# A change to a kernel

A Trainium2 kernel in raw Bass. Each change is traced through the code before it is run; then its result is given, and at the end why.

## The inputs

From the reference program:

~~~python
D_MODEL = 1024
BATCH = 1
SEQ = 512
DEPTH = 1
RET_HEADS = 4
RET_DK = 64
RET_DV = 128
RET_CHUNK = 128
DSA_HEADS = 8
DSA_KV_HEADS = 2
DSA_HD = 64
IDX_HEADS = 8
IDX_HD = 64
TOPK_MAX = 256
Q_BLOCK = 128
N_EXPERTS = 32
TOP_K = 4
D_EXPERT = D_MODEL
SWIGLU_LIMIT = 7.0
SWIGLU_ALPHA = 1.702
MOE_BLOCK = 128
EPS = 1e-6
RET_W = RET_HEADS * RET_DV
DSA_W = DSA_HEADS * DSA_HD
MIX_W = RET_W + DSA_W
IN_SPLITS = (RET_HEADS * RET_DK,
             RET_HEADS * RET_DK,
             RET_W,
             RET_W,
             DSA_HEADS * DSA_HD,
             DSA_KV_HEADS * DSA_HD,
             DSA_KV_HEADS * DSA_HD,
             IDX_HEADS * IDX_HD,
             IDX_HD,
             IDX_HEADS)
IN_COLS = sum(IN_SPLITS)
kernel_name = 'hybrid_retention_dsa_moe_layer'
_drawn_inputs = setup_inputs
def setup_inputs(seed: int = 0) -> dict:
    key = jax.random.key(seed)
    ks = jax.random.split(key, 16)
    f32 = jnp.float32
    def nrm(k, shape, scale):
        return jax.random.normal(k, shape, f32) * scale
    return {
        'x': nrm(ks[0], (BATCH, SEQ, D_MODEL), 1.0),
        'c': nrm(ks[1], (BATCH, D_MODEL), 1.0),
        'ada_w': nrm(ks[2], (DEPTH, D_MODEL, 6 * D_MODEL), 0.5 * D_MODEL ** -0.5),
        'ada_b': nrm(ks[3], (DEPTH, 6 * D_MODEL), 0.02),
        'norm1_g': 1.0 + nrm(ks[4], (DEPTH, D_MODEL), 0.02),
        'w_in': nrm(ks[5], (DEPTH, D_MODEL, IN_COLS), D_MODEL ** -0.5),
        'mix_scale': 1.0 + nrm(ks[6], (DEPTH, MIX_W), 0.02),
        'w_o': nrm(ks[7], (DEPTH, MIX_W, D_MODEL), MIX_W ** -0.5),
        'norm2_g': 1.0 + nrm(ks[8], (DEPTH, D_MODEL), 0.02),
        'router_w': nrm(ks[9], (DEPTH, D_MODEL, N_EXPERTS), D_MODEL ** -0.5),
        'router_b': nrm(ks[10], (DEPTH, N_EXPERTS), 0.01),
        'w_gu': nrm(ks[11], (DEPTH, N_EXPERTS, D_MODEL, 2 * D_EXPERT), D_MODEL ** -0.5),
        'b_gu': nrm(ks[12], (DEPTH, N_EXPERTS, 2 * D_EXPERT), 0.01),
        'w_down': nrm(ks[13], (DEPTH, N_EXPERTS, D_EXPERT, D_MODEL), D_EXPERT ** -0.5),
        'b_down': nrm(ks[14], (DEPTH, N_EXPERTS, D_MODEL), 0.01),
        'final_g': 1.0 + nrm(ks[15], (D_MODEL,), 0.02),
    }
def setup_inputs(seed=0):
    import zlib
    import numpy as np
    out = dict(_drawn_inputs(seed))
    spreads = {}
    factors = {'norm1_g': 3.105,
     'mix_scale': 6.937,
     'norm2_g': 11.527,
     'router_b': 21.462,
     'b_gu': 43.538,
     'b_down': 180.167,
     'final_g': 22.802}
    for name, (base, spread) in spreads.items():
        noise = np.random.default_rng([zlib.crc32(name.encode()), seed]).standard_normal(out[name].shape)
        drawn = base * np.exp(spread * noise) if base else spread * noise
        out[name] = __import__('jax').numpy.asarray(drawn.astype(out[name].dtype))
    for name, factor in factors.items():
        out[name] = (out[name] * factor).astype(out[name].dtype)
    return out
~~~

## The kernel

This version passes the check below. Parts that the changes do not touch are left out, as marked.

~~~python
import math
from contextlib import ExitStack
import numpy as np
import concourse.bass as bass
from concourse import mybir
ALU = mybir.AluOpType
ACT = mybir.ActivationFunctionType
AX = mybir.AxisListType
F32 = mybir.dt.float32
F32R = mybir.dt.float32r
BF16 = mybir.dt.bfloat16
I32 = mybir.dt.int32
U32 = mybir.dt.uint32
P = 128
D = 1024
S = 512
T = S // P
KD = D // P
EPS = 1e-6
RH, RDV = 4, 128
# ... lines 21 to 23 left out
E = 32
K = 4
# ... lines 26 to 37 left out
SLOT = 2048
SLOTS = 6
SEQUENCE = "A" * 8 + "WWWBBBWBWBBW" + "BWBBW" * 2 + "BBWBWB" + "OOOO"
LOAD_A, LOAD_W, LOAD_B, LOAD_O = [[n for n, m in enumerate(SEQUENCE) if m == which] for which in "AWBO"]
# ... lines 42 to 46 left out
AHEAD = 4
# ... lines 48 to 59 left out
A_M0 = A_RK + 2
A_RV = A_M0 + 1
# ... lines 62 to 78 stand in the diff
          w_gu, b_gu, w_down, b_down, final_g, out):
    x = x.rearrange("b s d -> (b s) d")
# ... lines 81 to 88 left out
    with ctx:
        def sb(name, shape, dt=F32):
            return ctx.enter_context(nc.sbuf_tensor(name, shape, dt))
        def sem(name):
            return ctx.enter_context(nc.semaphore(name))
# ... lines 94 to 99 stand in the diff
        area_at = nc.sbuf_base - 4 * AREA
        def view(at, *dims):
            n = int(np.prod(dims))
            assert at + n <= AREA, (at, dims)
            v = area[:, at:at + n]
            if len(dims) == 2:
                v = v.rearrange("p (a b) -> p a b", a=dims[0])
            if len(dims) == 3:
                v = v.rearrange("p (a b c) -> p a b c", a=dims[0], b=dims[1])
            return v
# ... lines 110 to 131 left out
        SC_AT = [None, 0, 256, 640]
        work = view(17824, 512)
        decay = view(15136, RH, S)
# ... lines 135 to 142 stand in the diff
        isl = view(5632, 2 * K, P)
        xg = view(16384, D)
        xgT = view(4608, KD, P)
        uc = view(11264, D)
        ys = view(12288, D)
        sg = view(13312, D)
        act = view(17408, D)
        g2_row = view(9216, D)
        fg_row = view(10240, D)
        b_raw = view(11264, 3 * D)
        b_part = view(14336, 3 * D // 2).bitcast(BF16)[0:96, :]
        ident = sb("ident", [P, P])
# ... lines 155 to 158 left out
        after = dist[:, P:2 * P]
# ... lines 160 to 165 left out
        vecT = sb("vecT", [P, 72])
# ... lines 167 to 170 left out
        modB = sb("modB", [P, 16])
        a1 = sb("a1", [P, KD])
        a2 = sb("a2", [P, KD])
        ss = sb("ss", [P, 16])
        rt = sb("rt", [P, 16])
        ri = sb("ri", [P, 16])
# ... lines 177 to 181 left out
        rb = sb("rb", [P, E])
# ... lines 183 to 196 left out
        sidx = sb("sidx", [P, 1], U32)
        with ExitStack() as projecting:
# ... lines 199 to 213 stand in the diff
        x_hi = sb("x_hi", [P, KD, P], F32R)
        x_lo = sb("x_lo", [P, KD, P], F32R)
# ... lines 216 to 229 left out
        landed = [sem(f"landed{i}") for i in range(SLOTS)]
        raw_in = [sem(f"raw_in{i}") for i in range(SLOTS)]
        hi_ready, lo_ready, chunk_used = sem("hi_ready"), sem("lo_ready"), sem("chunk_used")
        xhi_ready, xlo_ready = sem("xhi_ready"), sem("xlo_ready")
        ada_used = sem("ada_used")
# ... lines 235 to 241 stand in the diff
        csig_ready = sem("csig_ready")
# ... lines 243 to 246 left out
        affine_ready = sem("affine_ready")
# ... lines 248 to 255 left out
        scales_ready = sem("scales_ready")
# ... lines 257 to 263 stand in the diff
        places_ready, places_used = sem("places_ready"), sem("places_used")
# ... lines 265 to 267 left out
        tables_ready, bias_in, bias_ready = sem("tables_ready"), sem("bias_in"), sem("bias_ready")
# ... lines 269 to 281 left out
        def slot(n):
            s = n % SLOTS
            return ring[:, s * SLOT:(s + 1) * SLOT]
# ... lines 285 to 298 left out
        def half_done(h):
# ... lines 300 to 303 left out
            if h < 20:
                return dve_full, D_RG + T
            return act_full, A_RV + T * ((h - 20) // 2 + 1)
        def abank(j):
            return bank[j % 3]
# ... lines 309 to 314 stand in the diff
                self.i, self.n0 = i, CHUNKS * i
            def at(self, c):
                return self.n0 + c
            def raw_slot(self, c):
                return (c + 4) % SLOTS
            def landed(self, c):
                s = self.raw_slot(c)
                return raw_in[s], 16 * ((self.n0 + c + 4) // SLOTS + (1 if s >= 4 else 0))
        class Later:
# ... lines 324 to 327 left out
            def raw_slot(self, c):
                return c % SLOTS
# ... lines 330 to 335 stand in the diff
        def half_cols(n):
            return slice((n % 2) * 512, (n % 2) * 512 + 512)
        block = ctx.enter_context(nc.Block())
        @block.sync
        def _(sp):
            sp.dma_start(cs[:], c.rearrange("o (p k) -> p (o k)", p=P)).then_inc(small_in, 16)
            sp.dma_start(vec_in[0:48, :], ada_b.rearrange("o (j p) -> (o j) p", p=P)).then_inc(small_in, 16)
            sp.dma_start(vec_in[48:56, :], norm1_g.rearrange("o (j p) -> (o j) p", p=P)).then_inc(small_in, 16)
            sp.dma_start(vec_in[56:64, :], norm2_g.rearrange("o (j p) -> (o j) p", p=P)).then_inc(small_in, 16)
            sp.dma_start(vec_in[64:72, :], mix_scale.rearrange("o (j p) -> (o j) p", p=P)).then_inc(small_in, 16)
            for t in range(T):
                sp.dma_start(xs[:, t, :], x[t * P:(t + 1) * P, :]).then_inc(x_in[t], 16)
            def load(n, dst, src):
                sp.dma_start(dst, src).then_inc(landed[n % SLOTS], 16)
# ... lines 350 to 353 left out
            def slot_free(n):
                which = SEQUENCE[n]
                if which == "A":
                    sp.wait_ge(ada_used, LOAD_A.index(n) + 1)
                elif which == "B":
                    sp.wait_ge(rest_used, LOAD_B.index(n) + 1)
                elif which == "W":
                    sp.wait_ge(w_lo_ready, 2 * LOAD_W.index(n) + 2)
            def w_in_load(i, n):
                if i == 0:
                    d = wcols(n, 136)
                    sp.dma_start(d[:, :, 0:64], win[:, :, 2816:2880]).then_inc(key_in, 16)
                    sp.dma_start(d[:, :, 64:128], win[:, :, 2816:2880]).then_inc(key_in, 16)
                    load(n, d[:, :, 128:136], win[:, :, 2880:2888])
                elif i in (4, 5):
                    d = wcols(n)
                    for a in range(2):
                        for b in range(2):
# ... lines 372 to 374 left out
                            if (a, b) == (1, 1):
                                q.then_inc(landed[n % SLOTS], 16)
# ... lines 377 to 395 left out
            def gu_chunk(period, c, e):
                s = period.raw_slot(c)
                sp.dma_start(raw(s), w_gu[e, c * P:(c + 1) * P, :]).then_inc(raw_in[s], 16)
            def down_chunk(period, c, q, e):
                s = period.raw_slot(c)
                src = w_down[e, 2 * q * P:(2 * q + 2) * P, :].rearrange("(p k) n -> p k n", k=2)
                sp.dma_start(raw(s).rearrange("p (k n) -> p k n", k=2), src).then_inc(raw_in[s], 16)
            def raw_free(period, c):
                sp.wait_ge(lo_ready, period.at(c) - (SLOTS - 1))
            def opening(i, e):
                period = Opening(i)
# ... lines 407 to 416 stand in the diff
            def steady(i, e, e_before):
# ... lines 418 to 433 left out
            sp.wait_ge(tables_ready, 1)
# ... lines 435 to 444 left out
            sp.wait_ge(all_scattered, 1)
            for t in range(T):
                sp.dma_start(xs[:, t, :], sum_dram[t * P:(t + 1) * P, :]).then_inc(y_in[t], 16)
            for n in range(2 * T):
                t, cols = n // 2, half_cols(n)
                sp.wait_ge(out_ready, n + 1)
                sp.dma_start(out[t * P:(t + 1) * P, cols], xs[:, t, cols]).then_inc(out_done, 16)
            sp.wait_ge(out_done, 16 * 2 * T)
        @block.gpsimd
        def _(pool):
            steps = [0]
            def done(ins):
                steps[0] += 1
                ins.then_inc(pool_step, 1)
                pool.wait_ge(pool_step, steps[0])
# ... lines 460 to 490 left out
            pool.wait_ge(dve_taken, D_RG + T)
# ... lines 492 to 506 left out
                               g_vals[32 * g:32 * g + 1, :]).then_inc(g_stored, 16)
# ... lines 508 to 521 stand in the diff
                pool.wait_ge(xn2_ready, t + 1)
                pool.dma_start(xn2_dram[t * P:(t + 1) * P, :], xn2[:, t, :]).then_inc(xn2_stored, 16)
# ... lines 524 to 529 stand in the diff
            last_sum = pool.to_reg(S + P - 1)
            def gather():
                pool.indirect_dma_start(out=xg, out_offset=None, in_=xn2_dram,
                                        in_offset=bass.IndirectOffsetOnAxis(ap=gidx[:, 0:1], axis=0),
                                        bounds_check=last_token, oob_is_err=False).then_inc(gathered, 16)
            def choose_bias(sel, at, ready):
                pool.tensor_copy(sel[:], hot96[:, at].broadcast_to((96, P))).then_inc(ready, 1)
# ... lines 537 to 604 left out
        def _(a):
            steps = [0]
            def done(ins):
                steps[0] += 1
                ins.then_inc(act_step, 1)
                a.wait_ge(act_step, steps[0])
            def copy(dst, src, scale=1.0):
                return nc.scalar.activation(dst, src, ACT.Copy, scale=scale)
            def affine(dst, src, scale, bias):
                return nc.scalar.activation(dst, src, ACT.Identity, scale=scale, bias=bias)
# ... lines 615 to 685 left out
            def rows_out_of_bank(half):
                a.wait_ge(rest_used, KD * (half + 1))
                copy(mrow[:, half, :], bank[7][:]).then_inc(mrow_ready, 1)
            def turned_rows(half):
                j = (A_M0, A_M1)[half]
                src = abank(j).rearrange("p (j g r) -> p g j r", j=4, r=32)[:, 2 - 2 * half:4 - 2 * half, :, 0]
# ... lines 692 to 699 left out
            def sigmoid_rg(t):
                a.wait_ge(dve_full, D_RG + t + 1)
                nc.scalar.activation(rsig[:, t, :], dbank(D_RG + t)[:], ACT.Sigmoid).then_inc(rgsig_ready, 1)
            a.wait_ge(decay_raw, 1)
            for h in range(RH):
                nc.scalar.activation(decay[:, h, :], decay[:, RH - 1, :], ACT.Exp,
# ... lines 706 to 708 left out
            for c in range(2):
# ... lines 710 to 716 stand in the diff
                    done(nc.scalar.activation(sq[:, 0:P], b[:, n * P:(n + 1) * P], ACT.Square,
                                              accum_out=ss[:, n * RH + h:n * RH + h + 1]))
                copy(ro[:, :, h, :], b[:].rearrange("p (t e) -> p t e", t=T)).then_inc(ro_taken, 1)
# ... lines 720 to 728 left out
            def turned(i):
                q, t = divmod(i, T)
                a.wait_ge(turned_full, 2 * i + 1)
                if q >= 2:
                    a.wait_ge(values_full, q - 1)
# ... lines 734 to 736 left out
                copy(prT[:, 2 * (q % 2) + 1, 0:t + 1, t * P:(t + 1) * P],
                     bank[5][:, 0:(t + 1) * P].rearrange("p (m n) -> p m n", n=P)).then_inc(turned_odd, 1)
            def values_out(half):
# ... lines 740 to 752 stand in the diff
                    for k in range(RH):
                        retention_out(k)
                if TURN_LAG <= i < STEPS + TURN_LAG:
                    turned(i - TURN_LAG)
# ... lines 757 to 790 stand in the diff
                    a.wait_ge(xt_full, i * 2 + (half + 1))
                    for q in range(4):
                        k = 4 * half + q
                        last = affine(xgT[:, k, :], bank[6 + half][:, q * P:(q + 1) * P], a2[:, k:k + 1],
                                      modB[:, k:k + 1])
                    last.then_inc(xt_taken, 1)
                    a.wait_ge(xt_taken, i * 2 + (half + 1))
                    copy(x_hi[:, 4 * half:4 * half + 4, :], xgT[:, 4 * half:4 * half + 4, :]).then_inc(xhi_ready, 1)
# ... lines 799 to 806 left out
            first = 0
# ... lines 808 to 826 left out
            a.wait_ge(*half_done(W_HALVES - 1))
# ... lines 828 to 837 left out
            first = None
# ... lines 839 to 853 left out
        def _(pe):
            def free(j):
                if j >= 3:
                    pe.wait_ge(act_taken, j - 2)
            def dfree(j):
                if j >= 3 and j != D_RG + T - 1:
                    pe.wait_ge(dve_taken, j - 2)
            def have(n):
                pe.wait_ge(landed[n % SLOTS], 16 * (n // SLOTS + 1))
# ... lines 863 to 902 left out
            def exact(o, left_hi, left_lo, right_hi, right_lo, first, last):
                pe.matmul(o, left_hi, right_hi, start=first, stop=False)
                pe.matmul(o, left_hi, right_lo, start=False, stop=False)
                return pe.matmul(o, left_lo, right_hi, start=False, stop=last)
# ... lines 907 to 952 left out
            def by_token(o, h, t):
                pair, rows = slice(h % AHEAD, h % AHEAD + 2), slice(t * P, (t + 1) * P)
# ... lines 955 to 978 left out
            def ret_scores(h):
                lo = HD * (h % 2)
                for m in range(T):
                    j = D_RS + h * T + m
                    dfree(j)
                    pe.matmul(dbank(j)[:, 0:RS_W[m]], rkT[lo:lo + HD, h // 2, m * P:(m + 1) * P],
                              rqT[lo:lo + HD, h // 2, m * P:S], start=True, stop=True).then_inc(dve_full, 1)
            def ret_rows(h):
# ... lines 987 to 989 left out
                pe.wait_ge(dve_taken, D_RS + h * T + T)
# ... lines 991 to 1014 left out
            def turn_probs(i):
                t = i % T
                for b, taken in enumerate((turned_even, turned_odd)):
# ... lines 1018 to 1020 left out
                    for m in range(t + 1):
                        mm = pe.transpose(bank[4 + b][:, m * P:(m + 1) * P], pr[:, i % 4, b, m * P:(m + 1) * P],
                                          ident[:])
                    mm.then_inc(turned_full, 1)
            def values(q):
# ... lines 1026 to 1032 stand in the diff
                        mm = pe.matmul(bank[6 + b][at:at + HD, m * P:S], av[:, m, b * HD:(b + 1) * HD],
                                       prT[:, 2 * (q % 2) + b, m, m * P:S], start=(m == 0), stop=(m == T - 1))
# ... lines 1035 to 1041 stand in the diff
            pe.wait_ge(act_taken, A_RV + 2 * T)
            pe.wait_ge(ro_taken, RH)
            pe.wait_ge(dve_taken, D_RS + T * RH)
            for i in range(STEPS + VALUE_LAG):
                if i < STEPS:
                    logits(i)
                if i == STEPS:
                    pe.wait_ge(logits_taken, 2 * STEPS)
                    pe.wait_ge(ret_ready, T * RH)
                    for k in range(RH):
                        turn_retention(k)
                if TURN_LAG <= i < STEPS + TURN_LAG:
# ... lines 1054 to 1091 stand in the diff
                pe.wait_ge(hot_ready, t + 1)
                j = D_[f"c{t}"]
                dfree(j)
                for u in range(t + 1):
                    mm = pe.matmul(dbank(j)[:, 0:E], after if u == t else ones[:], hot32[:, u, :],
                                   start=(u == 0), stop=(u == t))
                mm.then_inc(dve_full, 1)
            def places(t):
                pe.wait_ge(places_ready, t + 1)
                for k in range(K):
                    n = (t % 2) * K + k
                    mm = pe.matmul(bank[7][:, 0:P], isl[:, n, :], isq[:, n, :], start=(t == 0 and k == 0),
# ... lines 1104 to 1109 stand in the diff
            turn_rows(0)
            mixed(2, 0)
# ... lines 1112 to 1130 left out
            pe.transpose(bank[1][:, 0:P], tabT, ident[:]).then_inc(table_full, 1)
# ... lines 1132 to 1150 left out
            def gate_up(period):
# ... lines 1152 to 1160 left out
                for c in range(GU):
                    pe.wait_ge(lo_ready, period.at(c) + 1)
                    for b in range(4):
                        cols = slice(b * 512, b * 512 + 512)
# ... lines 1165 to 1169 left out
            def down(period, c0):
# ... lines 1171 to 1178 left out
                for n in range(DN):
                    c = c0 + n
                    pe.wait_ge(lo_ready, period.at(c) + 1)
                    for k in range(2):
                        kk = 2 * n + k
                        for q in range(2):
                            cols = slice(k * D + q * 512, k * D + q * 512 + 512)
# ... lines 1186 to 1232 left out
        def _(v):
            steps = [0]
            def done(ins):
                steps[0] += 1
                ins.then_inc(dve_step, 1)
                v.wait_ge(dve_step, steps[0])
            tt, ts, stt = nc.vector.tensor_tensor, nc.vector.tensor_scalar, nc.vector.scalar_tensor_tensor
# ... lines 1240 to 1271 left out
            for n in range(3 * IH):
# ... lines 1273 to 1276 left out
                stt(out=o, in0=rel[:, n % 3, 0:w], scalar=iw[:, t, h:h + 1],
                    in1=future[:, S - w:S] if h == 0 else o, op0=ALU.mult, op1=ALU.add).then_inc(rel_added, 1)
                v.wait_ge(rel_added, n + 1)
            def lo(period, c):
                v.wait_ge(hi_ready, period.at(c) + 1)
                tt(e_lo[c % PARTS][:], raw(period.raw_slot(c)), e_hi[:, c % PARTS, :].bitcast(F32),
                   ALU.subtract).then_inc(lo_ready, 1)
            def x_rest(i):
                for half in range(2):
                    v.wait_ge(xhi_ready, i * 2 + (half + 1))
                    at = slice(4 * half, 4 * half + 4)
                    tt(x_lo[:, at, :], xgT[:, at, :], x_hi[:, at, :].bitcast(F32), ALU.subtract).then_inc(xlo_ready, 1)
            def act_rest(i):
                for half in range(2):
                    v.wait_ge(ahi_ready, i * 2 + (half - 1))
                    at = slice(4 * half, 4 * half + 4)
                    tt(act_lo[:, at, :], bank[6 + half].rearrange("p (k n) -> p k n", k=4),
                       act_hi[:, at, :].bitcast(F32), ALU.subtract).then_inc(alo_ready, 1)
# ... lines 1295 to 1312 left out
            for t in range(T):
                v.wait_ge(rgsig_ready, t + 1)
                tt(rgs[:, t, :], dbank(D_RG + t)[:], rsig[:, t, :], ALU.mult).then_inc(dve_taken, 1)
            def gate_rows():
                v.wait_ge(g_bias_in, 64)
                v.wait_ge(mrow_ready, 3)
# ... lines 1319 to 1326 stand in the diff
                    v.wait_ge(ro_full, h - 1)
                for m in range(T):
                    j = D_RS + h * T + m
                    v.wait_ge(dve_full, j + 1)
                    tt(rs[:, h % 2, RS_AT[m]:RS_AT[m] + RS_W[m]], dbank(j)[:, 0:RS_W[m]],
                       decay[:, h, 0:RS_W[m]], ALU.mult).then_inc(dve_taken, 1)
# ... lines 1333 to 1344 left out
            def normalised(i):
# ... lines 1346 to 1349 left out
                for b in range(2):
                    p = pr[:, i % 4, b, 0:w]
                    ts(p, p, pinv[:, i % 4, b:b + 1], None, ALU.mult).then_inc(norm_ready, 1)
            v.wait_ge(act_taken, A_M1 + 1)
            done(tt(modB[:], modB[:], vecT[:, 24:40], ALU.add))
# ... lines 1355 to 1360 stand in the diff
                    biased(i)
                if i == RET_FROM:
                    v.wait_ge(ro_summed, 1)
                    done(nc.vector.reciprocal(ri[:], rt[:]))
                for r in range(2 * (i - RET_FROM), 2 * (i - RET_FROM) + 2):
                    if 0 <= r < T * RH:
                        o = rgs[:, r // RH, (r % RH) * P:(r % RH + 1) * P]
                        stt(out=o, in0=ro[:, r // RH, r % RH, :], scalar=ri[:, r:r + 1], in1=o,
# ... lines 1369 to 1374 stand in the diff
                o = xs[:, t, q * 512:(q + 1) * 512]
                v.wait_ge(dve_full, j + 1)
                tt(tmp, dbank(j)[:], g_row[:, q * 512:(q + 1) * 512], ALU.mult).then_inc(dve_taken, 1)
                v.wait_ge(dve_taken, j + 1)
                tt(o, o, tmp, ALU.add).then_inc(x2_ready, 1)
                v.wait_ge(x2_ready, 2 * t + q + 1)
            def inverse(t):
                v.wait_ge(rms_root, 2 + t)
                nc.vector.reciprocal(ri[:, t:t + 1], rt[:, t:t + 1]).then_inc(rms_inv, 1)
# ... lines 1384 to 1390 stand in the diff
                done(nc.vector.tensor_copy(idxf[:, t * K:(t + 1) * K], idx8[:, t, 0:K]))
                o = hot[:, t * K:(t + 1) * K, :]
                done(tt(o, iota_p[:, 0:E].unsqueeze(1).broadcast_to((P, K, E)),
                        idxf[:, t * K:(t + 1) * K].unsqueeze(2).broadcast_to((P, K, E)), ALU.is_equal))
                nc.vector.tensor_reduce(hot32[:, t, :], o.rearrange("p k e -> p e k"), AX.X,
                                        ALU.add).then_inc(hot_ready, 1)
            def place(t):
                c4 = slice(t * K, (t + 1) * K)
                j = D_[f"c{t}"]
                v.wait_ge(dve_full, j + 1)
                tt(hotC, hot[:, c4, :], dbank(j)[:, 0:E].unsqueeze(1).broadcast_to((P, K, E)),
                   ALU.mult).then_inc(dve_taken, 1)
                v.wait_ge(dve_taken, j + 1)
# ... lines 1404 to 1414 left out
                at = (t % 2) * K
                tt(isq[:, at:at + K, :], iota_p.unsqueeze(1).broadcast_to((P, K, P)),
                   blk[:, c4].unsqueeze(2).broadcast_to((P, K, P)), ALU.is_equal)
                for k in range(K):
# ... lines 1419 to 1442 stand in the diff
            residual(3, 0)
# ... lines 1444 to 1473 left out
            ts(sel16[:], iota_p[:, 0:16], pos[:, 0:1], flag[:, 0:1], ALU.is_equal, ALU.mult).then_inc(table_in, 1)
            tt(dgate[:], top8[:, :, 0:K], top8[:, :, 0:1].broadcast_to((P, T, K)), ALU.subtract).then_inc(gate_diff, 1)
            lo(Opening(0), 1)
            v.wait_ge(table_full, 3)
            done(nc.vector.tensor_copy(dstf[:, E:48], bank[4][:, 0:16]))
# ... lines 1479 to 1485 stand in the diff
            v.wait_ge(gate_exp, 1)
            done(nc.vector.tensor_reduce(ss[:, 0:T], gates[:], AX.X, ALU.add))
            done(nc.vector.reciprocal(ri[:, 0:T], ss[:, 0:T]))
            tt(gates[:], gates[:], ri[:, 0:T].unsqueeze(2).broadcast_to((P, T, K)), ALU.mult).then_inc(gates_ready, 1)
            v.wait_ge(last_rows_in, 32)
            def clip(i, full):
                v.wait_ge(chunk_used, full)
                ts(uc, banks[:, 1024:2048], LIMIT + 1.0, 1.0 - LIMIT, ALU.min, ALU.max).then_inc(up_ready, 1)
            def swiglu(i):
                v.wait_ge(up_ready, i + 1)
                v.wait_ge(glu_ready, i + 1)
                stt(out=act, in0=sg, scalar=GLU_TOP, in1=uc, op0=ALU.min, op1=ALU.mult).then_inc(act_ready, 1)
            def rows_out(i, full):
# ... lines 1499 to 1502 left out
                stt(out=ys, in0=banks[:, 2048:3072], scalar=gate, in1=g2_row, op0=ALU.mult,
                    op1=ALU.mult).then_inc(y_ready, 1)
# ... lines 1505 to 1570 left out
~~~

## The check

Each version is built for the chip and then run in the instruction-level simulator with its race detector on. The run must end, and the outputs must be finite and agree with the reference within bounds. A version can fail by a data race, a semaphore race, a deadlock, NaN or inf, wrong values, a read of memory that it has not written, or a refusal by the build. The simulator fills memory that was never written with NaN and refuses most reads of bytes that still belong to an earlier tile.

## Change 1, to the kernel above

~~~diff
--- before.py
+++ after.py
@@ -62,17 +62,20 @@
 A_M1 = A_RV + 2 * T
 A_MIX = A_M1 + 1
 A_H2 = A_MIX + RH
+NOT_TAKEN = RH
 D_RG = 0
 D_RS = D_RG + T
 D_WO = D_RS + T * RH
-AFTER_MIX = [f"o{t}{q}" for t in range(T - 1) for q in range(2)] + ["l0", "o30", "c0", "l1", "o31"]
+AFTER_MIX = ["o00", "rb"] + [f"o{t}{q}" for t in range(T - 1) for q in range(2)][1:] + ["l0", "o30", "c0", "l1", "o31"]
 AFTER_MIX += ["c1", "l2", "l3", "c2", "c3"]
+MIX_ORDER = [0, 1, 2, 3, 4, 6, 5, 7]
 D_ = {name: D_WO + n for n, name in enumerate(AFTER_MIX)}
 W_HALVES = 24
 PAIRS = [(q, 4 + (q ^ 1)) for q in range(4)]
 STEPS = 4 * T
 TURN_LAG, VALUE_LAG = 3, 5
 RET_FROM = 5
+WO_AT = [5, 9]
 SPLIT_EVERY = 3
 H_DVE = 5
 def build(nc, x, c, ada_w, ada_b, norm1_g, w_in, mix_scale, w_o, norm2_g, router_w, router_b,
@@ -94,6 +97,7 @@
         banks = ctx.enter_context(nc.psum_tensor("bank", [P, 4096], F32))
         bank = [banks[:, 512 * i:512 * i + 512] for i in range(8)]
         ring = sb("ring", [P, SLOTS * SLOT])
+        ring_r = nc.alloc_sbuf_tensor_at("ring_r", [P, SLOTS * SLOT], F32R, offset=nc.sbuf_base - 4 * SLOTS * SLOT)
         xs = sb("xs", [P, T, D])
         AREA = 18440
         area = sb("area", [P, AREA])
@@ -135,8 +139,8 @@
         rsig = view(9760, T, S)
         sq = view(17184, 512)
         g_row = view(17408, D)
-        tmp = view(7168, 512)
-        xn2 = view(0, T, D)
+        tmp = view(8704, 512)
+        x2T = view(6656, 2, KD * P).rearrange("p b (k n) -> p b k n", k=KD)
         rw = view(4096, KD, E)
         lgt = view(4352, T, E)
         isq = view(4608, 2 * K, P)
@@ -199,15 +203,20 @@
             w_hi = projecting.enter_context(nc.sbuf_tensor("w_hi", [P, AHEAD, HALF], F32R))
             w_lo = projecting.enter_context(nc.sbuf_tensor("w_lo", [P, AHEAD, HALF], F32R))
         prT = nc.alloc_sbuf_tensor_at("prT", [P, 4, T, S], F32, offset=-(-nc.sbuf_base // 32) * 32)
+        xn2 = nc.alloc_sbuf_tensor_at("xn2", [P, T, D], F32, offset=-(-nc.sbuf_base // 32) * 32 + 8 * SLOT)
         e_hi = sb("e_hi", [P, PARTS, SLOT], F32R)
         e_lo_at = [nc.sbuf_base, nc.sbuf_base + 4 * SLOT, area_at, area_at + 4 * SLOT]
         e_lo = [nc.alloc_sbuf_tensor_at(f"e_lo{n}", [P, SLOT], F32R, offset=at) for n, at in enumerate(e_lo_at)]
+        wo_hi2, wo_hi3 = [nc.alloc_sbuf_tensor_at(f"wo_hi{n}", [P, SLOT], F32R, offset=area_at + 4 * at)
+                          for n, at in ((2, 15136), (3, 0))]
         act_hi = nc.alloc_sbuf_tensor_at("act_hi", [P, KD, P], F32R, offset=area_at + 4 * 5632)
         act_lo = nc.alloc_sbuf_tensor_at("act_lo", [P, KD, P], F32R, offset=area_at + 4 * 6656)
         with ExitStack() as first:
             h_lo = first.enter_context(nc.sbuf_tensor("h_lo", [P, KD, S], F32R))
             h_hi = first.enter_context(nc.sbuf_tensor("h_hi", [P, KD, S], F32R))
+        mix_lo = nc.alloc_sbuf_tensor_at("mix_lo", [P, KD, S], F32R, offset=-(-nc.sbuf_base // 32) * 32)
         ring_more = sb("ring_more", [P, 2 * SLOT])
+        mix_hi = nc.alloc_sbuf_tensor_at("mix_hi", [P, KD, S], F32R, offset=-(-nc.sbuf_base // 32) * 32)
         with ExitStack() as second:
             hT = second.enter_context(nc.sbuf_tensor("hT", [P, KD, S], F32))
             ro = hT[:, 0:4, :].rearrange("p t (h e) -> p t h e", h=RH)
@@ -235,7 +244,9 @@
         silu_ready, rest_used, mrow_ready = sem("silu_ready"), sem("rest_used"), sem("mrow_ready")
         g_ready = sem("g_ready")
         w_hi_ready, w_lo_ready, rg_half = sem("w_hi_ready"), sem("w_lo_ready"), sem("rg_half")
-        wo_used = sem("wo_used")
+        wo_used, wo_hi_ready, wo_lo_ready = sem("wo_used"), sem("wo_hi_ready"), sem("wo_lo_ready")
+        mix_hi_ready, mix_lo_ready = sem("mix_hi_ready"), sem("mix_lo_ready")
+        rw_ready = sem("rw_ready")
         act_full, act_taken = sem("act_full"), sem("act_taken")
         dve_full, dve_taken = sem("dve_full"), sem("dve_taken")
         dve_step, act_step, pool_step = sem("dve_step"), sem("act_step"), sem("pool_step")
@@ -257,7 +268,7 @@
         logits_full, logits_taken, prob_ready = sem("logits_full"), sem("logits_taken"), sem("prob_ready")
         inv_ready, norm_ready, turned_full = sem("inv_ready"), sem("norm_ready"), sem("turned_full")
         turned_even, turned_odd = sem("turned_even"), sem("turned_odd")
-        values_full, values_taken = sem("values_full"), sem("values_taken")
+        values_full = sem("values_full")
         x2_ready, xn2_ready, xn2_stored = sem("x2_ready"), sem("xn2_ready"), sem("xn2_stored")
         router_in = sem("router_in")
         hot_ready = sem("hot_ready")
@@ -309,6 +320,8 @@
         def hbank(k):
             return bank[1 + k % 7]
         def dbank(j):
+            if j >= D_WO:
+                return bank[4 + (j - D_WO) % 3]
             return bank[3] if j == D_RG + T - 1 else bank[4 + j % 3]
         class Opening:
             def __init__(self, i):
@@ -330,6 +343,8 @@
             def landed(self, c):
                 s = c % SLOTS
                 return raw_in[s], self.i * 32 + 16 * (c // SLOTS + (1 if s >= 4 else 0))
+        wo_hi = [ring_r[:, 4 * SLOT:5 * SLOT], ring_r[:, 5 * SLOT:6 * SLOT], wo_hi2[:], wo_hi3[:]]
+        wo_lo = [ring_r[:, n * SLOT:(n + 1) * SLOT] for n in range(4)]
         def rows_of(t):
             rows = ring[:, t * K * D:(t + 1) * K * D] if t < T - 1 else ring_more[:]
             return rows.rearrange("p (k d) -> p k d", k=K)
@@ -407,10 +422,8 @@
                 for c in range(GU):
                     if i > 0 or c >= SLOTS:
                         raw_free(period, c)
-                    elif c == 0:
-                        sp.wait_ge(rest_used, 2 * KD)
-                    elif 2 <= c < 5:
-                        sp.wait_ge(wo_used, c - 1)
+                    elif c < 5:
+                        sp.wait_ge(wo_used, (1, 2, 1, 2, 3)[c])
                     elif c == 5:
                         sp.wait_ge(dve_full, D_["o31"] + 1)
                     gu_chunk(period, c, e)
@@ -508,14 +521,12 @@
             pool.wait_ge(g_stored, 64)
             pool.wait_ge(ro_taken, RH)
             pool.dma_start(g_row, g_dram[0].partition_broadcast(P)).then_inc(g1_in, 16)
-            pool.wait_ge(act_taken, A_MIX + RH)
-            pool.wait_ge(values_taken, 4)
+            pool.wait_ge(mix_lo_ready, KD)
             pool.dma_start(rw, router_w.rearrange("(k p) e -> p k e", p=P)).then_inc(router_in, 16)
             pool.dma_start(rb[:], router_b[0].partition_broadcast(P)).then_inc(router_in, 16)
             for j in range(3):
                 pool.dma_start(b_raw[32 * j:32 * j + 32, 0:2048], b_gu).then_inc(bias_in, 16)
                 pool.dma_start(b_raw[32 * j:32 * j + 32, 2048:3072], b_down).then_inc(bias_in, 16)
-            done(nc.gpsimd.memset(xg, 0.0))
             pool.dma_start(g2_row, g_dram[1].partition_broadcast(P)).then_inc(last_rows_in, 16)
             pool.dma_start(fg_row, final_g.partition_broadcast(P)).then_inc(last_rows_in, 16)
             for t in range(T):
@@ -524,6 +535,8 @@
                 pool.wait_ge(x2_ready, 2 * t + 2)
                 pool.dma_start(sum_dram[t * P:(t + 1) * P, :], xs[:, t, :]).then_inc(sum_stored, 16)
             pool.dma_start(sum_dram[S:S + P, :], xs[:, 0, :]).then_inc(sum_stored, 16)
+            pool.wait_ge(dve_full, D_["o31"] + 1)
+            done(nc.gpsimd.memset(xg, 0.0))
             pool.wait_ge(xn2_stored, 16 * T)
             pool.wait_ge(lists_ready, 1)
             last_token, last_row = pool.to_reg(S - 1), pool.to_reg(S * K - 1)
@@ -710,7 +723,18 @@
                 for t in range(T):
                     take(A_RV + c * T + t, rv[:, t, 256 * c:256 * c + 256], 1.0, abank(A_RV + c * T + t)[:, 0:256])
             rows_out_of_bank(1)
+            def wo_hi_part(n):
+                r = LOAD_O[n]
+                a.wait_ge(landed[r % SLOTS], 16 * (r // SLOTS + 1))
+                if n == 0:
+                    a.wait_ge(w_lo_ready, W_HALVES)
+                    a.wait_ge(rest_used, 2 * KD)
+                if n == 2:
+                    a.wait_ge(dve_taken, D_RS + T * RH)
+                copy(wo_hi[n], slot(r)).then_inc(wo_hi_ready, 1)
             for h in range(RH):
+                if h in (1, 2):
+                    wo_hi_part(h - 1)
                 b = bank[3 + 4 * (h % 2)]
                 a.wait_ge(ro_full, h + 1)
                 for n in range(T):
@@ -740,13 +764,15 @@
                 a.wait_ge(values_full, 2 * half + 2)
                 for n in range(2):
                     k = 4 + 2 * n + half
-                    copy(hT[:, k, :], bank[6 + n][:], vecT[:, 64 + k:65 + k]).then_inc(values_taken, 1)
+                    copy(mix_hi[:, k, :], bank[6 + n][:], vecT[:, 64 + k:65 + k]).then_inc(mix_hi_ready, 1)
             def retention_out(k):
                 j = A_MIX + k
                 a.wait_ge(act_full, j + 1)
-                copy(hT[:, k, :], abank(j)[:], vecT[:, 64 + k:65 + k]).then_inc(act_taken, 1)
+                copy(mix_hi[:, k, :], abank(j)[:], vecT[:, 64 + k:65 + k]).then_inc(mix_hi_ready, 1)
             nc.scalar.activation(rt[:], ss[:], ACT.Sqrt, scale=1.0 / RDV, bias=epsc[:]).then_inc(ro_summed, 1)
             for i in range(STEPS + VALUE_LAG):
+                if i in WO_AT:
+                    wo_hi_part(2 + WO_AT.index(i))
                 if i < STEPS:
                     probs(i)
                 if i == STEPS:
@@ -757,34 +783,40 @@
                 if i - VALUE_LAG == 2 * T:
                     values_out(0)
             values_out(1)
-            def normal(t):
+            def root(t):
                 a.wait_ge(x2_ready, 2 * t + 2)
                 done(nc.scalar.activation(xn2[:, t, :], xs[:, t, :], ACT.Square, accum_out=ss[:, t:t + 1]))
                 nc.scalar.activation(rt[:, t:t + 1], ss[:, t:t + 1], ACT.Sqrt, scale=1.0 / D,
                                      bias=epsc[:]).then_inc(rms_root, 1)
+            def normal(t):
                 a.wait_ge(rms_inv, 2 + t)
                 copy(xn2[:, t, :], xs[:, t, :], ri[:, t:t + 1]).then_inc(xn2_ready, 1)
-            def h2(t):
+            def turned_rows_out(t):
+                if t >= 2:
+                    a.wait_ge(dve_full, D_[f"l{t - 2}"] + 1)
                 for half in range(2):
                     j = A_H2 + 2 * t + half
                     a.wait_ge(act_full, j + 1)
-                    for q in range(4):
-                        k = 4 * half + q
-                        last = affine(hT[:, k, t * P:(t + 1) * P], abank(j)[:, q * P:(q + 1) * P], a2[:, k:k + 1],
-                                      modB[:, k:k + 1])
-                    last.then_inc(act_taken, 1)
+                    copy(x2T[:, t % 2, 4 * half:4 * half + 4, :],
+                         abank(j)[:].rearrange("p (k n) -> p k n", k=4)).then_inc(act_taken, 1)
+            root(0)
             normal(0)
+            turned_rows_out(0)
+            root(1)
             normal(1)
-            h2(0)
-            h2(1)
+            turned_rows_out(1)
+            root(2)
             normal(2)
-            h2(2)
+            turned_rows_out(2)
+            root(3)
+            turned_rows_out(3)
             normal(3)
-            h2(3)
             def hi(period, c):
                 a.wait_ge(*period.landed(c))
                 if period.i is not first or c >= PARTS:
                     a.wait_ge(chunk_used, period.at(c) - (PARTS - 1))
+                if period.i is first and c == 2:
+                    a.wait_ge(xn2_stored, 16 * T)
                 copy(e_hi[:, c % PARTS, :], raw(period.raw_slot(c))).then_inc(hi_ready, 1)
             def x_parts(i):
                 for half in range(2):
@@ -1026,7 +1058,8 @@
                 pe.wait_ge(turned_even, T * q + T)
                 pe.wait_ge(turned_odd, T * q + T)
                 if q == 2:
-                    pe.wait_ge(values_taken, 2)
+                    pe.wait_ge(mix_hi_ready, 2)
+                    pe.wait_ge(mix_lo_ready, 2)
                 for m in range(T):
                     for b, h in enumerate(PAIRS[q]):
                         at = HD * (h % 2)
@@ -1035,7 +1068,9 @@
                 mm.then_inc(values_full, 1)
             def turn_retention(k):
                 j = A_MIX + k
-                free(j)
+                if k == RH - 1:
+                    pe.wait_ge(mix_hi_ready, 3)
+                    pe.wait_ge(mix_lo_ready, 3)
                 for t in range(T):
                     mm = pe.transpose(abank(j)[:, t * P:(t + 1) * P], rgs[:, t, k * P:(k + 1) * P], ident[:])
                 mm.then_inc(act_full, 1)
@@ -1054,38 +1089,46 @@
                     turn_probs(i - TURN_LAG)
                 if i >= VALUE_LAG and (i - VALUE_LAG) % T == T - 1:
                     values((i - VALUE_LAG) // T)
-            pe.wait_ge(act_taken, A_MIX + RH)
-            pe.wait_ge(values_taken, 4)
             def mixed(t, q):
                 j = D_[f"o{t}{q}"]
                 dfree(j)
-                for k in range(KD):
-                    n = LOAD_O[k // 2]
-                    if (t, q) == (0, 0) and k % 2 == 0:
-                        have(n)
-                    w = slot(n).rearrange("p (k n) -> p k n", k=2)
-                    mm = pe.matmul(dbank(j)[:], hT[:, k, t * P:(t + 1) * P], w[:, k % 2, q * 512:(q + 1) * 512],
-                                   start=(k == 0), stop=(k == KD - 1))
-                    if (t, q) == (T - 1, 1) and k % 2 == 1 and k < KD - 1:
+                for n, k in enumerate(MIX_ORDER):
+                    if (t, q) == (0, 0):
+                        pe.wait_ge(mix_lo_ready, (6, 6, 6, 6, 6, 6, 8, 8)[n])
+                        pe.wait_ge(wo_lo_ready, k // 2 + 1)
+                    rows, cols = slice(t * P, (t + 1) * P), slice((k % 2) * D + q * 512, (k % 2) * D + q * 512 + 512)
+                    mm = exact(dbank(j)[:], mix_hi[:, k, rows], mix_lo[:, k, rows], wo_hi[k // 2][:, cols],
+                               wo_lo[k // 2][:, cols], n == 0, n == KD - 1)
+                    if (t, q) == (T - 1, 1) and k in (1, 3, 5):
                         mm.then_inc(wo_used, 1)
                 mm.then_inc(dve_full, 1)
+            def router_bias():
+                pe.wait_ge(router_in, 32)
+                pe.wait_ge(affine_ready, 2)
+                j = D_["rb"]
+                dfree(j)
+                for k in range(KD):
+                    mm = pe.matmul(dbank(j)[:, 0:E], modB[:, k:k + 1].broadcast_to((P, P)), rw[:, k, :],
+                                   start=(k == 0), stop=(k == KD - 1))
+                mm.then_inc(dve_full, 1)
             def turn_rows(t):
-                pe.wait_ge(xn2_ready, t + 1)
+                pe.wait_ge(x2_ready, 2 * t + 2)
                 for half in range(2):
                     j = A_H2 + 2 * t + half
-                    free(j)
+                    if j >= A_H2 + 3:
+                        pe.wait_ge(act_taken, j - 2 - NOT_TAKEN)
                     for q in range(4):
                         at = (4 * half + q) * P
-                        mm = pe.transpose(abank(j)[:, q * P:(q + 1) * P], xn2[:, t, at:at + P], ident[:])
+                        mm = pe.transpose(abank(j)[:, q * P:(q + 1) * P], xs[:, t, at:at + P], ident[:])
                     mm.then_inc(act_full, 1)
             def router_logits(t):
-                pe.wait_ge(act_taken, A_H2 + 2 * t + 2)
+                pe.wait_ge(act_taken, A_H2 - NOT_TAKEN + 2 * t + 2)
                 if t == 0:
-                    pe.wait_ge(router_in, 32)
+                    pe.wait_ge(rw_ready, 2)
                 j = D_[f"l{t}"]
                 dfree(j)
                 for k in range(KD):
-                    mm = pe.matmul(dbank(j)[:, 0:E], hT[:, k, t * P:(t + 1) * P], rw[:, k, :],
+                    mm = pe.matmul(dbank(j)[:, 0:E], x2T[:, t % 2, k, :], rw[:, k, :],
                                    start=(k == 0), stop=(k == KD - 1))
                 mm.then_inc(dve_full, 1)
             def counts(t):
@@ -1104,6 +1147,7 @@
                                    stop=(t == T - 1 and k == K - 1))
                 mm.then_inc(places_used, 1)
             mixed(0, 0)
+            router_bias()
             mixed(0, 1)
             mixed(1, 0)
             mixed(1, 1)
@@ -1319,8 +1363,13 @@
                 for half in range(2):
                     at = slice(64 * half, 64 * half + 64)
                     tt(g_vals[at, :], mrow[at, half, :], g_vals[at, :], ALU.add).then_inc(g_ready, 1)
+            def wo_lo_part(n):
+                v.wait_ge(wo_hi_ready, n + 1)
+                tt(wo_lo[n], slot(LOAD_O[n]), wo_hi[n].bitcast(F32), ALU.subtract).then_inc(wo_lo_ready, 1)
             v.wait_ge(decay_ready, RH)
             for h in range(RH):
+                if h >= 2:
+                    wo_lo_part(h - 2)
                 if h == 2:
                     gate_rows()
                 if h >= 2:
@@ -1355,6 +1404,10 @@
             stt(out=a2[:], in0=modB[:, 8:16], scalar=1.0, in1=vecT[:, 56:64], op0=ALU.add,
                 op1=ALU.mult).then_inc(affine_ready, 1)
             v.wait_ge(g_stored, 64)
+            def mix_rest(n, k, src):
+                v.wait_ge(mix_hi_ready, n + 1)
+                stt(out=mix_lo[:, k, :], in0=src, scalar=vecT[:, 64 + k:65 + k], in1=mix_hi[:, k, :].bitcast(F32),
+                    op0=ALU.mult, op1=ALU.subtract).then_inc(mix_lo_ready, 1)
             v.wait_ge(ro_full, RH)
             for i in range(STEPS + TURN_LAG):
                 if i < STEPS:
@@ -1369,6 +1422,17 @@
                             op0=ALU.mult, op1=ALU.mult).then_inc(ret_ready, 1)
                 if 1 <= i < STEPS + 1:
                     normalised(i - 1)
+                if i - 1 in WO_AT:
+                    wo_lo_part(2 + WO_AT.index(i - 1))
+                if i == STEPS:
+                    mix_rest(2, 0, abank(A_MIX)[:])
+                if i - VALUE_LAG == 2 * T:
+                    mix_rest(0, 4, bank[6][:])
+                    mix_rest(1, 6, bank[7][:])
+            for k in range(1, RH):
+                mix_rest(2 + k, k, abank(A_MIX + k)[:])
+            mix_rest(6, 5, bank[6][:])
+            mix_rest(7, 7, bank[7][:])
             v.wait_ge(g1_in, 16)
             def residual(t, q):
                 j = D_[f"o{t}{q}"]
@@ -1384,7 +1448,8 @@
             def choose(t):
                 j = D_[f"l{t}"]
                 v.wait_ge(dve_full, j + 1)
-                tt(lgt[:, t, :], dbank(j)[:, 0:E], rb[:], ALU.add).then_inc(dve_taken, 1)
+                stt(out=lgt[:, t, :], in0=dbank(j)[:, 0:E], scalar=ri[:, t:t + 1], in1=rb[:], op0=ALU.mult,
+                    op1=ALU.add).then_inc(dve_taken, 1)
                 v.wait_ge(dve_taken, j + 1)
                 done(nc.vector.max(top8[:, t, :], lgt[:, t, :]))
                 done(nc.vector.max_index(idx8[:, t, :], top8[:, t, :], lgt[:, t, :]))
@@ -1419,24 +1484,36 @@
                     n = t * K + k
                     last = ts(isl[:, at + k, :], iota_p, rank[:, n:n + 1], tok4[:, n:n + 1], ALU.is_equal, ALU.mult)
                 last.then_inc(places_ready, 1)
-            def bias_parts():
-                v.wait_ge(bias_in, 16 * 6)
-                done(ts(b_raw[0:96, 1024:2048], b_raw[0:96, 1024:2048], 1.0, None, ALU.add))
-                done(nc.vector.tensor_copy(b_part, b_raw[0:96, :]))
-                done(tt(b_raw[0:96, :], b_raw[0:96, :], b_part, ALU.subtract))
-                done(nc.vector.tensor_copy(b_part[32:64, :], b_raw[32:64, :]))
-                done(nc.vector.tensor_copy(b_part[64:96, :], b_raw[64:96, :]))
-                done(tt(b_raw[64:96, :], b_raw[64:96, :], b_part[64:96, :], ALU.subtract))
-                nc.vector.tensor_copy(b_part[64:96, :], b_raw[64:96, :]).then_inc(bias_ready, 1)
+            def bias_part(n):
+                if n == 0:
+                    v.wait_ge(bias_in, 16 * 6)
+                    done(ts(b_raw[0:96, 1024:2048], b_raw[0:96, 1024:2048], 1.0, None, ALU.add))
+                    done(nc.vector.tensor_copy(b_part, b_raw[0:96, :]))
+                elif n == 1:
+                    done(tt(b_raw[0:96, :], b_raw[0:96, :], b_part, ALU.subtract))
+                elif n == 2:
+                    done(nc.vector.tensor_copy(b_part[32:64, :], b_raw[32:64, :]))
+                    done(nc.vector.tensor_copy(b_part[64:96, :], b_raw[64:96, :]))
+                else:
+                    done(tt(b_raw[64:96, :], b_raw[64:96, :], b_part[64:96, :], ALU.subtract))
+                    nc.vector.tensor_copy(b_part[64:96, :], b_raw[64:96, :]).then_inc(bias_ready, 1)
             residual(0, 0)
+            j = D_["rb"]
+            v.wait_ge(dve_full, j + 1)
+            tt(rb[:], rb[:], dbank(j)[:, 0:E], ALU.add).then_inc(dve_taken, 1)
+            v.wait_ge(dve_taken, j + 1)
+            tt(rw, rw, a2[:].unsqueeze(2).broadcast_to((P, KD, E)), ALU.mult).then_inc(rw_ready, 2)
             residual(0, 1)
+            bias_part(0)
             inverse(0)
             residual(1, 0)
+            bias_part(1)
             residual(1, 1)
+            bias_part(2)
             inverse(1)
-            bias_parts()
             v.wait_ge(late_consts, 1)
             residual(2, 0)
+            bias_part(3)
             residual(2, 1)
             choose(0)
             inverse(2)
@@ -1479,7 +1556,7 @@
             done(nc.vector.tensor_copy(hot96[:, E:48], bank[5][0:96, 0:16]))
             done(nc.vector.tensor_copy(over_i[:], bank[4][0:1, 32:49]))
             lists(E, 48).then_inc(tables_ready, 1)
-            v.wait_ge(xn2_stored, 16 * T)
+            v.wait_ge(dve_full, D_["o31"] + 1)
             lo(Opening(0), 2)
             lo(Opening(0), 3)
             x_rest(0)
~~~

### Trace

1. The hunks in order.
- Constants: `NOT_TAKEN`, `MIX_ORDER` and `WO_AT` are new; "rb" becomes the second entry after `D_WO`.
- `ring_r` is an F32R name over `ring`.
- `tmp` moves to area 8704, `x2T` sits at 6656, and `xn2` leaves the area for prT + 16 KiB.
- `wo_hi2` is put at area element 15136 and `wo_hi3` at 0. `mix_lo` shares bytes with `ring_more`, `mix_hi` with `hT`.
- New semaphores are wo_hi/lo_ready, mix_hi/lo_ready and rw_ready; `values_taken` goes.
- `dbank` rotates from `D_WO`. `wo_hi` and `wo_lo` are lists over ring slots and the two aliases.
- SP: the opening loads wait on other `wo_used` counts. Pool: it waits on `mix_lo_ready`, and the memset of `xg` moves after o31.
- ACT: splits `wo` and the mix, and splits root from normal; `hi` gains a wait at c == 2.
- PE: three-product `mixed`, `router_bias`, and transposes of `xs`.
- DVE: `wo_lo_part`, `mix_rest`, scaled `choose`, and `bias_part` in four pieces placed among the residuals.

2. dve counts. `D_WO` = 4 + 16 = 20. The order is o00=20, rb=21, o01=22, o10=23, o11=24, o20=25, o21=26. PE issues `mixed(0, 0)`, `router_bias()`, `mixed(0, 1)`; DVE takes residual(0,0), the rb add, residual(0,1). The orders agree. Banks are 4, 5, 6, 4, and `dfree(23)` waits for `dve_taken` 21, which is o00 read. Banks 4 and 5 were freed by `turned_even/odd` before values(3). Bank 6 is first written by o01, after `mix_lo_ready` 8 in o00. This closes.

3. act counts. `retention_out` no longer raises `act_taken`, so it stands at A_MIX = A_H2 - 4 before the turned rows. `turn_rows` waits j - 2 - 4 for j >= A_H2 + 3, which is the item three back. `router_logits` waits A_H2 - 4 + 2t + 2. Both match. With `free(j)` gone, A_MIX + 2 reuses the bank of A_M1. DVE passes `v.wait_ge(act_taken, A_M1 + 1)` before any `ret_ready`, and PE waits `ret_ready` 16, so A_M1 has been taken from that bank; PE's wait for `logits_taken` 2 * STEPS comes before these transposes too.

4. Mix split order. ACT raises `mix_hi_ready` for k = 4, 6 at i = 13, for 0..3 at i = 16, then for 5, 7. DVE's `mix_rest(n, k)` has n = 0:4, 1:6, 2:0, 3..5:1..3, 6:5, 7:7. PE's thresholds are 6 for the first six of `MIX_ORDER` and 8 for 5 and 7. Could k = 3 of `turn_retention` deadlock? It needs mix_hi 3 (ACT's retention_out(0), fed by PE's k = 0) and mix_lo 3 (DVE at i = 16, after normalised(15)). Neither depends on k = 3, so there is no cycle. values(2) overwrites banks 6 and 7 only after both readers reached 2. DVE reads a bank only after ACT's copy of it.

5. Ring. LOAD_O is 36..39, slots 0..3; `wo_lo[n]` overwrites its own raw slot elementwise. Slots 4 and 5 last held loads 34 (W) and 35 (B), covered by the waits on `w_lo_ready` 24 and `rest_used` 2*KD. The opening loads go to slots 4,5,0,1,2 with `wo_used` 1,2,1,2,3, raised after k = 1, 3, 5 of o31's matmuls. k = 4 and 5 precede the third rise. Slot 3 waits for o31. This closes.

6. `xn2` and prT. `xn2` covers prT elements 2 and 3, first written after x2_ready 2, hence after values(3) on PE. It shares bytes with e_hi parts 2 and 3 if e_hi begins at the same base, and `a.wait_ge(xn2_stored, 16 * T)` at c == 2 covers the reuse.

7. Router. The logits become ri * (x2 · a2·rw) + (rb + shift·rw). `router_bias` reads raw `rw`, and DVE scales `rw` only after that dve_full; PE waits `rw_ready` 2. The algebra holds. At `x2T`, slot t % 2 is rewritten after dve_full of l(t-2).

8. Area tenants that overlap `wo_hi2`. It is [P, 2048] F32R at element 15136, so it covers 15136..17184, exactly `decay`. ACT writes it after `dve_taken` D_RS + T*RH, so decay's reads are over. `xg` is 16384..17408; its memset now follows `dve_full` of o31. `b_raw` is 11264..14336, disjoint. `b_part = view(14336, 3 * D // 2)` takes 1536 words, 14336..15872. That meets `wo_hi2` in 15136..15872, 736 words, on partitions 0..95.

9. Does anything keep `b_part`'s writer away until o31 is done? `bias_part(0)` runs right after `residual(0, 1)` and does `done(nc.vector.tensor_copy(b_part, b_raw[0:96, :]))`. Its waits are `bias_in` 96 and DVE's own steps. `residual(0, 1)` proves only that o01 finished on PE. PE still has o10, o11, o20, o21, o30 and o31 to run, each reading `wo_hi[k // 2][:, cols]` with k = 4, that is wo_hi2 words 0..511 for q = 0 and 512..1023 for q = 1. Words 0..735 are the ones overwritten.

10. Is there an order the other way, PE after DVE? o10 waits `dve_taken` 21, o11 waits 22, o20 waits 23 (o01's product). All of these rises precede `bias_part(0)`. So o10, o11 and o20 are ordered neither before nor after the copy. o21 waits for 24 (o10 taken), which follows the copy, so it reads bias bits as weights. `bias_part(2)` writes partitions 32..95 again while later mixes may run. The old `bias_parts()` could use these words because what had lived there, `decay` last, was no longer read; the alias at 15136 is new.

11. `wo_hi3` at 0..2048: DVE writes e_lo[2] there only after dve_full of o31. Its earlier tenants lie in left-out views, so nothing is concluded about the write at i = 9.

12. Weighing. The counts, banks and ring reuse close. The `b_part` copy against PE's reads of `wo_hi2` is unordered for o10, o11 and o20 on every schedule, and the race detector meets it before the wrong sums reach the output. Wrong values would follow from o21 onward. The forecast is a data race in SBUF.

Verdict before the run: it fails with a data race (chance of passing: 4 in 100).

### Result

The version failed with a data race.

~~~text
RaceCondition: Single-core race (core 0)
WRITE(area) without proper synchronization with prior op READ(wo_hi2_56) which is PE instruction #1228, but this WRITE is only synchronized with PE instructions through #1213.
Prior Instruction I-3282 :  PE Matmult out=[dt.float32@bank_set+2048:[[4096, 128], [1, 512]]] in=[dt.float32r@wo_hi2_56_set:[[2048, 128], [1, 512]], dt.float32r@mix_lo_60_set+2176:[[4096, 128], [1, 128]]] start_tensor_calc=False stop_tensor_calc=False tile_size=(128, 128) tile_position=(0, 0) 
Current Instruction I-5060 : DVE TensorCopy wait:S[dve_step]>=107 out=[dt.bfloat16@area_set+28672:[[36880, 96], [1, 3072]]] in=[dt.float32@area_set+11264:[[18440, 96], [1, 3072]]]  update:S[dve_step]++1
~~~

## Trying a fix

Steps 8 to 10 found this fault. DVE's WRITE(area), `tensor_copy(b_part, b_raw[0:96, :])` at 28672 in bfloat16 elements (word 14336), meets wo_hi2 from word 15136. PE #1228 still reads it; DVE is synchronized only through #1213. Staging the split elsewhere until o31 keeps its spread.

~~~diff
--- before.py
+++ after.py
@@ -156,4 +156,5 @@
         b_raw = view(11264, 3 * D)
         b_part = view(14336, 3 * D // 2).bitcast(BF16)[0:96, :]
+        b_early = view(2048, 3 * D // 2).bitcast(BF16)[0:96, :]
         ident = sb("ident", [P, P])
         ones = sb("ones", [P, P])
@@ -1489,13 +1490,13 @@
                     v.wait_ge(bias_in, 16 * 6)
                     done(ts(b_raw[0:96, 1024:2048], b_raw[0:96, 1024:2048], 1.0, None, ALU.add))
-                    done(nc.vector.tensor_copy(b_part, b_raw[0:96, :]))
+                    done(nc.vector.tensor_copy(b_early, b_raw[0:96, :]))
                 elif n == 1:
-                    done(tt(b_raw[0:96, :], b_raw[0:96, :], b_part, ALU.subtract))
+                    done(tt(b_raw[0:96, :], b_raw[0:96, :], b_early, ALU.subtract))
                 elif n == 2:
-                    done(nc.vector.tensor_copy(b_part[32:64, :], b_raw[32:64, :]))
-                    done(nc.vector.tensor_copy(b_part[64:96, :], b_raw[64:96, :]))
+                    done(nc.vector.tensor_copy(b_early[32:64, :], b_raw[32:64, :]))
+                    done(nc.vector.tensor_copy(b_early[64:96, :], b_raw[64:96, :]))
                 else:
-                    done(tt(b_raw[64:96, :], b_raw[64:96, :], b_part[64:96, :], ALU.subtract))
-                    nc.vector.tensor_copy(b_part[64:96, :], b_raw[64:96, :]).then_inc(bias_ready, 1)
+                    done(tt(b_raw[64:96, :], b_raw[64:96, :], b_early[64:96, :], ALU.subtract))
+                    done(nc.vector.tensor_copy(b_early[64:96, :], b_raw[64:96, :]))
             residual(0, 0)
             j = D_["rb"]
@@ -1551,4 +1552,6 @@
             ts(sel16[:], iota_p[:, 0:16], pos[:, 0:1], flag[:, 0:1], ALU.is_equal, ALU.mult).then_inc(table_in, 1)
             tt(dgate[:], top8[:, :, 0:K], top8[:, :, 0:1].broadcast_to((P, T, K)), ALU.subtract).then_inc(gate_diff, 1)
+            nc.vector.tensor_copy(b_part, b_early).then_inc(bias_ready, 1)
+            v.wait_ge(bias_ready, 1)
             lo(Opening(0), 1)
             v.wait_ge(table_full, 3)
~~~

`dgate` reads all of `top8`, so DVE has likely passed l3, which follows o31; the last copy is then behind every read of `wo_hi2`. Words 2048 to 3583 held the old `xn2` and wait for `e_lo[3]`, written after the copy. Two risks remain: a left-out tenant there, and a left-out waiter that needs `bias_ready` before the tables, which would deadlock. Other faults of the large change may also show; passing is somewhat likelier than not. Chance of passing: 66 in 100.

The patched version passed the check.

The pass confirms the cause: the split is now staged off `wo_hi2`, and `b_part` is filled behind o31. That cures the fault, though the patched version was not run on a chip. It gives up an early `bias_ready` and adds one copy; the four pieces keep their places among the residuals. That DVE had passed l3 before the last copy, that words 2048 to 3583 were free, and that nothing needed `bias_ready` sooner, were guesses at left-out lines; the pass shows no conflict in the simulator.

## Why change 1 failed

While bytes that two names share hold data still to be read through one name, a write through the other is safe only behind the last of those reads, and `residual(0, 1)` waits for an earlier product. The rule comes from the code and the message. Before the change, matmuls took these weights from `slot(n)` in the ring, so `b_part` met none. The fault would be real on a chip: the Trainium skill's page "Trainium Architecture — The Big Picture" calls unsynchronised access by two engines a real hazard, and o21 would read bias bits as weights (not run).

The trace in hindsight. The forecast was right, and steps 8 to 10 decided it: the 736-word overlap, the missing wait in `bias_part(0)`, and o10 unordered with the copy. Step 6's reuse of e_hi rests on an "if" about bases, and step 11 leaves the earlier tenants of 0..2048 open because the lines are left out. The patched version keeps `wo_hi3` at 0 and the `xn2` placement, so in the simulator neither raised an error. The trace named no second fault, and none showed.

To carry over. When a change gives a buffer a fixed offset inside a shared area, or moves another tenant's writer earlier, compute both word ranges and check that the writer waits for the last reader of the data it overwrites, not for an earlier product of the same loop.
